# A change to a kernel

A Trainium2 kernel in raw Bass. Each change is traced through the code before it is run; then its result is given, and at the end why.

## The inputs

From the reference program:

~~~python
D_MODEL = 1024
BATCH = 1
SEQ = 256
DEPTH = 2
GRID_W = 64
CTX_LEN = 256
N_MIXERS = 4
Q_BLOCK = 128
ROPE_BASE = 10000.0
EPS = 1e-6
NEG_INF = -1e30
GQA_HEADS = 16
GQA_KV_HEADS = 4
GQA_HEAD_DIM = 64
MLA_HEADS = 16
MLA_NOPE_DIM = 64
MLA_ROPE_DIM = 32
MLA_V_DIM = 64
MLA_Q_LORA = 384
MLA_KV_LORA = 256
DIFF_HEADS = 8
DIFF_HEAD_DIM = 64
NA_HEADS = 16
NA_HEAD_DIM = 64
NA_ROWS = 8
NA_COLS = 16
NA_QROWS = Q_BLOCK // GRID_W
FFN_DIM = 2816
N_EVEN = (DEPTH + 1) // 2
N_ODD = DEPTH // 2
MIX_WIDTH = 1024
A_GROUPS = 4
A_GROUP_DIM = 128
A_WIDTH = A_GROUPS * A_GROUP_DIM
CHUNK = 128
SGU_LN_EPS = 1e-5
B_HEADS = 8
B_HEAD_DIM = 64
B_WIDTH = B_HEADS * B_HEAD_DIM
DECAY_LORA = 64
ICLR_LORA = 64
GATE_LORA = 128
B_IN = 3 * B_WIDTH + DECAY_LORA + ICLR_LORA + GATE_LORA
RWKV_GN_EPS = 64e-5
IN0 = 2 * A_WIDTH + B_IN
C_HEADS = 8
C_KV_HEADS = 2
C_GROUP = C_HEADS // C_KV_HEADS
C_HEAD_DIM = 64
C_WIDTH = C_HEADS * C_HEAD_DIM
KV_WIDTH = C_KV_HEADS * C_HEAD_DIM
N_BRANCH = 3
def setup_inputs(seed=0):
    out = dict(first_inputs(seed))
    for name, value in second_inputs(seed + 1).items():
        if name != "x":
            out[name + "_2"] = value
    return out
def setup_inputs(seed=0):
    import zlib
    import numpy as np
    out = dict(_drawn_inputs(seed))
    spreads = {}
    factors = {'norm1_g': 5.851,
     'gqa_q_norm_g': 8.0,
     'gqa_k_norm_g': 8.0,
     'mla_q_norm_g': 8.0,
     'mla_kv_norm_g': 8.0,
     'rwkv_w2_2': 4.327,
     'nsa_cmp_pos_k_2': 19.951,
     'moe_router_b_2': 3.997,
     'sgu_ln_b_2': 7.167,
     'rwkv_gn_b_2': 2.767}
    for name, (base, spread) in spreads.items():
        noise = np.random.default_rng([zlib.crc32(name.encode()), seed]).standard_normal(out[name].shape)
        drawn = base * np.exp(spread * noise) if base else spread * noise
        out[name] = jnp.asarray(drawn.astype(out[name].dtype))
    for name, factor in factors.items():
        out[name] = (out[name] * factor).astype(out[name].dtype)
    return out
~~~

## The kernel

This version passes the check below. Parts that the changes do not touch are left out, as marked.

~~~python
import math
from contextlib import ExitStack
import numpy as np
import concourse.bass as bass
from concourse import mybir
F32 = mybir.dt.float32
F32R = mybir.dt.float32r
ALU = mybir.AluOpType
ACT = mybir.ActivationFunctionType
AX = mybir.AxisListType.X
SQRT = "sqrt_and_others"
SLOT = 2048
# ... lines 13 to 16 left out
CAP = 128
CRW = 1536
EPW = 33 * 8
class Signals:
    def __init__(self, nc, ctx, known):
        self.nc, self.ctx, self.known = nc, ctx, known
        self.sems, self.n, self.events = {}, {}, {}
# ... lines 24 to 27 left out
    def did(self, name, *events):
        self.n[name] = self.n.get(name, 0) + 1
        for ev in events:
            assert ev not in self.events, ev
            self.events[ev] = (name, self.n[name])
        return self.sem(name), 1
# ... lines 34 to 39 left out
    def at(self, *ev):
        if self.known is None:
            return None, 1
        return self.known[ev]
    def last(self, name):
        return name, self.n[name]
class Lane:
    def __init__(self, e, S):
        self.e, self.S, self.past = e, S, {}
    def wait_ge(self, name, v):
        if name is not None and self.past.get(name, 0) < v:
            self.e.wait_ge(self.S.sem(name), v)
            self.past[name] = v
    def mm(self, out, lhsT, rhs, start, stop):
        return self.e.matmul(out, lhsT, rhs, start=start, stop=stop)
# ... lines 55 to 58 left out
    def transpose(self, out, in_, ident):
        return self.e.transpose(out, in_, ident)
    def act(self, out, in_, func, **kw):
        return self.e.activation(out, in_, func, **kw)
    def stt(self, out, in0, s, in1, op0, op1):
        return self.e.scalar_tensor_tensor(out=out, in0=in0, scalar=s, in1=in1, op0=op0, op1=op1)
    def tt(self, out, in0, in1, op):
        return self.e.tensor_tensor(out, in0, in1, op)
    def ts(self, out, in0, s1, s2, op0, op1=None):
        if op1 is None:
            return self.e.tensor_scalar(out, in0, s1, None, op0)
        return self.e.tensor_scalar(out, in0, s1, s2, op0, op1)
    def cp(self, out, in_):
        return self.e.tensor_copy(out, in_)
    def recip(self, out, in_):
        return self.e.reciprocal(out, in_)
    def rmax(self, out, in_, negate=None):
# ... lines 76 to 88 left out
        self.chunk, self.unit, self.at, self.cn, self.ends = chunk, unit, at, cn, False
# ... lines 90 to 138 left out
        c, at, _, fill = self.units[u]
# ... lines 140 to 172 left out
def consts():
# ... lines 174 to 179 left out
    for half in range(2):
# ... lines 181 to 191 left out
        half = rot // 2
# ... lines 193 to 232 left out
    pos = np.arange(256, dtype=np.float32)
# ... lines 234 to 257 left out
def layout():
# ... lines 259 to 274 left out
    def ffn_up(names, idx, tiles, after=None):
# ... lines 276 to 311 left out
    for half in range(2):
# ... lines 313 to 333 left out
    place = {"w2": ("rwkv_w2_2", 64, 0), "a2": ("rwkv_a2_2", 64, 64), "g2": ("rwkv_g2_2", 128, 0)}
    taken = 0
    for n, m in enumerate(RWKV_ORDER):
# ... lines 337 to 339 left out
        for which, f in low[taken:{3: 4, 4: 9, 5: 12}.get(n, taken)]:
            name, rows, at = place[which]
# ... lines 342 to 355 left out
    for j in range(4):
        for q, c0 in enumerate((1304, 1816, 2328)):
# ... lines 358 to 390 left out
def pipeline(n, stages):
    for i in range(n + len(stages) - 1):
        for lag, f in enumerate(stages):
# ... lines 394 to 400 left out
def rows3(ap, n):
    return ap.rearrange("p (a n) -> p a n", n=n)
# ... lines 403 to 421 left out
def program(nc, ctx, known):
    S = Signals(nc, ctx, known)
    did, at, landed, last = S.did, S.at, S.landed, S.last
# ... lines 425 to 429 left out
    def sb(name, cols, dt=F32):
        return ctx.enter_context(nc.sbuf_tensor(name, [128, cols], dt))
# ... lines 432 to 437 left out
    def over(name, of, col, cols, dt=F32):
        return nc.alloc_sbuf_tensor_at(name, [128, cols], dt, offset=base[of] + 4 * col)
    x = home("x", 4096)[:, :].rearrange("p (j n) -> p j n", n=512)
    h = home("h", 4096)[:, :].rearrange("p (j n) -> p j n", n=512)
    R1, R2 = home("R1", 12288), home("R2", 12288)
    CR, C0, VEC = sb("CR", CRW), sb("C0", C0W), sb("VEC", 704)
# ... lines 444 to 447 left out
    RQ = sb("RQ", 64)[:, :].rearrange("p (i n) -> p i n", n=16)
    FLAG = ctx.enter_context(nc.sbuf_tensor("FLAG", [128, 1], mybir.dt.int32))
    ring = sb("ring", RING * SLOT)
    WHI, WLO = sb("WHI", UNITS * UNIT, F32R), sb("WLO", UNITS * UNIT, F32R)
# ... lines 452 to 463 stand in the diff
    HID = [over("HID%d" % i, "R1", 5632 * i, 5632, F32R)[:, :].rearrange("p (j n) -> p j n", n=256) for i in range(2)]
    ps = [ctx.enter_context(nc.psum_tensor("ps%d" % i, [128, 512], F32)) for i in range(8)]
    ident, ones, blk = C0[:, 0:128], C0[:, 128:256], C0[:, 256:384]
    MEANS = {1024: C0[:, 384:385], 384: C0[:, 385:386], 256: C0[:, 386:387]}
    HALF_MEAN, HALF_SUM, PARTS = C0[:, 387:389], C0[:, 389:391], C0[:, 391:395]
    SQ = R2[:, 11264:12288].rearrange("p (a n) -> p a n", a=2)
    SQP = R2[:, 11264:12288]
# ... lines 471 to 481 left out
    def take(pe, label, freed):
        i = turn_of.pop(0)
        turn_of.append(i)
        if i in freed_by:
            pe.wait_ge(*at(*freed_by[i]))
        freed_by[i] = freed
        bank_of[label] = i
        S.events["bank", label] = i
        return ps[i]
# ... lines 491 to 494 left out
    def bank(*label):
        return ps[known["bank", label] if known else 0]
    def hi_units(a, units):
        for u in units:
# ... lines 499 to 504 left out
            a.act(WHI[:, o:o + UNIT], src, ACT.Copy).then_inc(*did("w_hi", ("hi", u)))
    def lo_units(e, units):
        for u in units:
            c, col, _, _ = F.units[u]
            o = (u % UNITS) * UNIT
            e.wait_ge(*at("hi", u))
            src = ring[:, (c % RING) * SLOT + col:(c % RING) * SLOT + col + UNIT]
            e.tt(WLO[:, o:o + UNIT], src, WHI[:, o:o + UNIT], ALU.subtract).then_inc(
                *did("w_lo", ("lo", u)))
    def split_of(p, o=0):
        return WHI[:, p.at:p.at + p.cn], WLO[:, p.at:p.at + p.cn]
    def raw_of(p, rows=slice(0, 128)):
        b = (p.chunk % RING) * SLOT + p.at
        return ring[rows, b:b + p.cn]
    def closes(p, *events):
        if p.ends:
            events = events + ((("unit", p.unit) if p.unit is not None else ("raw", p.chunk)),)
        return events
    def project_group(pe, st, g, label, freed, N, X, needs):
        b = take(pe, label, freed)
        K = len(st.groups[g])
        for k, [(_, _, p)] in enumerate(st.groups[g]):
            pe.wait_ge(*at("lo", p.unit))
# ... lines 528 to 530 left out
            events = closes(p, *([label] if k == K - 1 else []))
            if events:
                m.then_inc(*did("group", *events))
# ... lines 534 to 577 left out
        nb = n["N"] // 128
# ... lines 579 to 583 left out
        nb = NORM[c]["N"] // 128
        v.wait_ge(*at("root", c))
        v.recip(RT[:, 0:nb], ROOT[:, 0:nb]).then_inc(*did("recip", ("rt", c)))
    def spread_pe(pe, c, col=0):
# ... lines 588 to 591 left out
        for i in range(n["N"] // 128):
            t = pe.mm(b[:, 128 * i:128 * i + 128], RT[:, col + i:col + i + 1].broadcast_to([128, 128]), ident, True, True)
        t.then_inc(*did("spread", ("rs", c)))
# ... lines 595 to 639 left out
    def norm_pool(g, c):
        n = NORM[c]
        for k in range(n["tiles"]):
            if by_dve(c, k):
                continue
            for s, (o, w) in enumerate(n["segs"]):
                z = slice(n["t0"] + o, n["t0"] + o + w)
                g.wait_ge(*at("nh", c, k, s))
                if n["shift"]:
                    d = n["dst"](k)[:, o:o + w]
                    g.ts(d, d, n["shift"](k, s), None, ALU.add).then_inc(*did("pool_step"))
                    g.wait_ge(*last("pool_step"))
                g.tt(HLO[:, k, z], h[:, k, z], HHI[:, k, z], ALU.subtract).then_inc(*did("h_lo_pool", ("nl", c, k, s)))
# ... lines 653 to 671 left out
    def double_pe(pe):
# ... lines 673 to 677 left out
        t.then_inc(*did("spread", ("rs_x",)))
# ... lines 679 to 684 left out
    def gains_dve(v):
# ... lines 686 to 689 left out
        v.ts(GF[:, 1:16:2], g, 1.0 / 1024, None, ALU.mult).then_inc(*did("start"))
# ... lines 691 to 720 left out
    def project_block(pe, st, groups, needs, step=None):
        bs = [take(pe, label, freed) for label, freed, _, _ in groups]
        K = len(st.groups[0])
        for k in range(K):
            for ev in needs(k):
                pe.wait_ge(*at(*ev))
            for i, (label, _, N, X) in enumerate(groups):
                [(_, _, p)] = st.groups[i][k]
                pe.wait_ge(*at("lo", p.unit))
                m = pe.mm3(bs[i][:, 0:N], split_of(p), X(k), k == 0, k == K - 1)
                events = closes(p, *([label] if k == K - 1 else []))
                if events:
                    m.then_inc(*did("group", *events))
    def normed(c):
        return lambda k: [("nl", c, k, s) for s in range(len(NORM[c]["segs"]))]
    def ada_out_dve(v, layer, m):
# ... lines 737 to 741 left out
        v.tt(o, bank("ada", layer, m)[:, 0:16].rearrange("p (j s) -> p j s", s=2), bias, ALU.add).then_inc(
            *did("mod", ("mod0", layer, m)))
        if m in (1, 4):
# ... lines 745 to 748 left out
            v.stt(go, o, 1.0, gb, ALU.add, ALU.mult).then_inc(*did("mod", ("mod", layer, m)))
# ... lines 750 to 760 left out
        for kk, p in enumerate(pieces):
# ... lines 762 to 790 left out
        for kk in range(2):
# ... lines 792 to 817 left out
        for half in range(2):
# ... lines 819 to 828 left out
    def residual_dve(v, key, j, t0, N, gates, needs=()):
# ... lines 830 to 833 left out
        if gates is None:
            v.tt(x[:, j, t0:t0 + N], b[:, 0:N], x[:, j, t0:t0 + N], ALU.add).then_inc(*did("x", ("x", key, j)))
# ... lines 836 to 843 left out
    def out_pe(pe, key, st, N, X, needs, c, before=None):
# ... lines 845 to 855 left out
    def out_dve(v, key, st, t0, N, gates, c, nxt, needs=(), norm_needs=(), after=None):
# ... lines 857 to 864 left out
    def out_act(a, st, c, nxt, after=None):
# ... lines 866 to 877 left out
    class Ffn:
# ... lines 879 to 897 left out
        def up_dve(self, v, j, half):
# ... lines 899 to 903 left out
            v.stt(u3[:, :, 1:256], p3[:, :, 0:255], V("ffn_conv_w", (self.layer, 0), c), u3[:, :, 1:256],
                  ALU.mult, ALU.add).then_inc(*did("conv_taps"))
            v.wait_ge(*last("conv_taps"))
            v.stt(u3[:, :, 0:255], p3[:, :, 1:256], V("ffn_conv_w", (self.layer, 2), c), u3[:, :, 0:255],
                  ALU.mult, ALU.add).then_inc(*did("conv_taps", ("tap", self.key, j, half)))
# ... lines 909 to 919 left out
        def part_pool(self, g, j):
            g.wait_ge(*at("hid_hi", self.key, j))
            g.tt(HID[1][:, j, :], self.u(j, 0), HID[0][:, j, :], ALU.subtract).then_inc(
# ... lines 923 to 977 left out
    def down0_pe(pe):
        st = L["down0"]
        for half in range(2):
            bs = [take(pe, ("group", "down0", 4 * half + j), ("x", "down0", 4 * half + j)) for j in range(4)]
            for k in range(22):
                pe.wait_ge(*at("d_lo", half, k))
                for j, [(_, _, p)] in enumerate(st.groups[22 * half + k]):
                    pe.wait_ge(*at("lo", p.unit))
# ... lines 986 to 995 left out
    def down0_order(st, parts, units, finish, step=None):
        for half in range(2):
# ... lines 998 to 1017 left out
    def d_low(v, half, k):
        v.wait_ge(*at("d_hi", half, k))
        v.tt(DLO[:, k % 2, :], ffn0.hid[:, k, :], DHI[:, k % 2, :], ALU.subtract).then_inc(*did("d_lo", ("d_lo", half, k)))
    def down0_act(a):
        def step(half, k):
            if half and k in (4, 7, 10, 13):
                square_act(a, 2, k // 3 - 1)
# ... lines 1025 to 1043 left out
    class Attention:
# ... lines 1045 to 1060 left out
        def max_dve(self, v, i):
# ... lines 1062 to 1066 left out
            for z in range(2):
                v.rmax(m[:, nq * z:nq * z + nq], rows3(bank("S", self.key, i, z)[:, :], 128 * nk), negate=True).then_inc(
# ... lines 1069 to 1079 left out
        def exp_act(self, a, i):
# ... lines 1081 to 1083 left out
            if i >= 2:
                a.wait_ge(*at("turned", self.key, i - 2))
# ... lines 1086 to 1092 left out
        def normalise_dve(self, v, i):
# ... lines 1094 to 1101 left out
            t.then_inc(*did("softmax", ("weights", self.key, i)))
        def turn_pe(self, pe, i):
            pr, q0, nq, nk = self.items[i]
            bs = [take(pe, ("T", self.key, i, z), ("pt", self.key, i, z)) for z in range(2)]
            pe.wait_ge(*at("weights", self.key, i))
# ... lines 1107 to 1111 left out
            t.then_inc(*did("turned", ("turned", self.key, i)))
        def copy(self, e, i, z):
            e.wait_ge(*at("turned", self.key, i))
# ... lines 1115 to 1144 left out
        def low_pool(self, g, pr):
            g.wait_ge(*at("att_hi", self.key, pr))
            g.tt(self.parts(pr)[1], self.out(pr), self.parts(pr)[0], ALU.subtract).then_inc(
# ... lines 1148 to 1168 left out
    def gqa_spread_pe(pe, m):
# ... lines 1170 to 1175 left out
        t.then_inc(*did("spread", ("gks", m)))
# ... lines 1177 to 1181 left out
    def gqa_pe(pe):
        st, steps = L["gqa_in"], L["ada0"]
        project_block(pe, st, [(("gq", m), ("gsq", m), 512, hx(0, 512)) for m in GQA_ORDER[:4]], normed(0))
        after = [[(gqa_sum_pe, 8), (gqa_sum_pe, 9), (gqa_sum_pe, 0), (gqa_sum_pe, 1), (gqa_rope_pe, 0), (gqa_rope_pe, 1)],
                 [(gqa_spread_pe, 8), (gqa_spread_pe, 9), (gqa_sum_pe, 2), (gqa_rope_pe, 2)],
                 [(gqa_rope_pe, 8), (gqa_rope_pe, 9), (gqa_sum_pe, 3), (gqa_rope_pe, 3)],
                 [(gqa_sum_pe, 4), (gqa_rope_pe, 4)], [(ada_turn_pe, 2), (gqa_sum_pe, 5), (gqa_rope_pe, 5)],
                 [(gqa_sum_pe, 6), (gqa_rope_pe, 6)]]
# ... lines 1190 to 1199 left out
        for t4 in range(4):
            b = take(pe, ("gv", t4), ("gvt", t4))
            for k, p in enumerate(pieces):
                pe.wait_ge(*at("lo", p.unit))
# ... lines 1204 to 1249 left out
    def gqa_rope_dve(v, m):
# ... lines 1251 to 1256 left out
        v.tt(d, d, t, ALU.add).then_inc(*did("qk", ("gfin", m)))
    def gqa_dve(v):
# ... lines 1259 to 1278 left out
        for t4 in range(4):
            v.wait_ge(*at("gv", t4))
            v.cp(gVT[:, t4, :], bank("gv", t4)[:, 0:256]).then_inc(*did("v_copy", ("gvt", t4)))
            if t4 == 0:
# ... lines 1283 to 1286 left out
                v.ts(RQ, RQ, 0.125, None, ALU.mult).then_inc(*did("qk", ("rq",)))
# ... lines 1288 to 1303 left out
    def attend_pe(pe, A, step=None):
# ... lines 1305 to 1314 left out
    def attend_act(a, A, step=None):
# ... lines 1316 to 1324 left out
    def attend_dve(v, A, step=None):
# ... lines 1326 to 1366 left out
    def mla_pe(pe):
# ... lines 1368 to 1387 left out
        def turned(hd):
# ... lines 1389 to 1401 left out
        for half in range(2):
# ... lines 1403 to 1457 left out
        for half in range(2):
# ... lines 1459 to 1671 left out
    def rwkv_in_dve(v):
        v.ts(OMK, VEC[:, vcols["rwkv_k_a_2", (0,)]:vcols["rwkv_k_a_2", (0,)] + 4], -1.0, 1.0, ALU.mult, ALU.add).then_inc(
            *did("kk", ("omk",)))
        def gate():
# ... lines 1676 to 1701 left out
            for g in range(4):
                v.wait_ge(*at("sg", g))
                sc = SQ[:, g % 2, 0:256]
# ... lines 1705 to 1729 left out
        def keys():
            for f in range(4):
                v.wait_ge(*at("pm", 4 + f))
                v.ts(KK[:, f, :], KP(f), V("rwkv_k_k_2", (0,), f), None, ALU.mult).then_inc(*did("kk", ("kk", f)))
            yield
            v.wait_ge(*at("kgain"))
            v.tt(PBm[:, 4:8, :], PBm[:, 4:8, :], KH, ALU.mult).then_inc(*did("kk", ("kp",)))
            v.wait_ge(*at("kroot"))
            v.ts(KRT, KRT, 1e-12, None, ALU.max).then_inc(*did("kk"))
            v.wait_ge(*last("kk"))
            v.recip(KRT, KRT).then_inc(*did("kk", ("krt",)))
            yield
            for i in range(2):
                fs = slice(2 * i, 2 * i + 2)
                v.wait_ge(*at("kks", i))
                v.tt(KK[:, fs, :], KK[:, fs, :], rows3(bank("kks", i)[:, :], 256), ALU.mult).then_inc(*did("kk", ("kk_n", i)))
            v.wait_ge(*last("kk"))
            v.tt(AA, AA, KK, ALU.mult).then_inc(*did("kk"))
        def exponents():
            v.wait_ge(*last("scan"))
            v.ts(MID, LL[:, :, :, 64], CE, None, ALU.mult)
            v.ts(NMID, LL[:, :, :, 64], -CE, None, ALU.mult).then_inc(*did("decay_mid", ("mid",)))
            v.tt(EC, LL[:, :, 0, 128], LL[:, :, 0, 64], ALU.subtract).then_inc(*did("decay_mid"))
            v.wait_ge(*last("decay_mid"))
            v.tt(EC, EC, LL[:, :, 1, 64], ALU.add).then_inc(*did("decay_mid", ("ec0",)))
            v.wait_ge(*last("kk"))
# ... lines 1756 to 1761 left out
    def rwkv_in_pool(g):
        def group(n, m):
# ... lines 1764 to 1766 left out
            g.tt(dif[n % 2], raw_t[n % 2][:, 0:256], raw_t[n % 2][:, 1:257], ALU.subtract).then_inc(*did("shift", ("dif", n)))
# ... lines 1768 to 1789 left out
    def solve_pe(pe):
        def product(c, gram, g):
            name, l, r, _, _ = gram
            lo, mid, hi = 128 * c, 128 * c + 64, 128 * c + 128
# ... lines 1794 to 1803 left out
        for c in range(2):
            lo, hi = 128 * c, 128 * c + 128
            for g in range(2):
# ... lines 1807 to 1811 left out
                t.then_inc(*did("turned", ("zt", c, g)))
# ... lines 1813 to 1935 left out
    def solve_dve(v):
# ... lines 1937 to 1941 left out
        v.wait_ge(*last("kk"))
# ... lines 1943 to 1954 left out
        def begin(c):
# ... lines 1956 to 1960 left out
            v.tt(MM, MB, row3(CR[:, 384:448], 8), ALU.mult).then_inc(*did("grams"))
# ... lines 1962 to 1964 left out
            v.tt(MZ, row3(UNIT64, 8), MM, ALU.subtract).then_inc(*did("grams", ("mz", c, 0, 0), ("mz", c, 0, 1)))
        begin(0)
        for c in range(2):
            for lv in range(1, 7):
                masked(c, *LATER[lv - 1])
                for g in range(2):
# ... lines 1971 to 1974 left out
                    v.tt(MX[:, gs, :], MX[:, gs, :], rows3(bank("lx", c, lv, g)[:, 0:256], 64), ALU.subtract).then_inc(
                        *did("levels", ("mx", c, lv, g)))
                    v.wait_ge(*at("lz", c, lv, g))
                    v.tt(MZ[:, gs, :], MZ[:, gs, :], rows3(bank("lz", c, lv, g)[:, 0:256], 64), ALU.subtract).then_inc(
# ... lines 1979 to 1986 left out
            v.cp(Y[:, :, lo_of(c):lo_of(c) + 128], rows3(bank("y", c)[:, :], 128)).then_inc(*did("grams", ("y", c)))
# ... lines 1988 to 1999 left out
    def solve_pool(g_):
# ... lines 2001 to 2008 left out
        for c in range(2):
            for lv in range(1, 6):
                for g in range(2):
# ... lines 2012 to 2015 left out
                    g_.tt(MM[:, gs, :], MB[:, gs, :], row3(CR[:, 384 + 64 * lv:448 + 64 * lv], 4), ALU.mult).then_inc(
# ... lines 2017 to 2026 left out
    def centre_dve(v, c):
        y = Y[:, :, of_chunk(c)]
        v.wait_ge(*at("om", c))
        v.stt(y, rows3(bank("om", c)[:, :], 128), -1.0 / 64, y, ALU.mult, ALU.add).then_inc(*did("outs", ("oc", c)))
# ... lines 2031 to 2045 left out
    def roots_pe(pe, c):
# ... lines 2047 to 2052 left out
        t.then_inc(*did("spread", ("ors", c)))
# ... lines 2054 to 2128 left out
    def rwkv_out_dve(v):
# ... lines 2130 to 2134 left out
        for c in range(2):
            v.wait_ge(*at("yh", 4 + c))
            v.tt(HLO[:, 4:8, of_chunk(c)], h[:, 4:8, of_chunk(c)], HHI[:, 4:8, of_chunk(c)], ALU.subtract).then_inc(
                *did("h_lo", ("yl", 4 + c)))
    def rwkv_out_pool(g):
        for k in range(4):
            g.wait_ge(*at("yh", k))
            g.tt(HLO[:, k, 0:256], h[:, k, 0:256], HHI[:, k, 0:256], ALU.subtract).then_inc(*did("h_lo_pool", ("yl", k)))
# ... lines 2143 to 2180 left out
    def glu_pool(g):
        for j in range(22):
            g.wait_ge(*at("hid_hi", "glu", j))
            g.tt(HID[1][:, j, :], sg_t[:, 2 + j % 2, :], HID[0][:, j, :], ALU.subtract).then_inc(
# ... lines 2185 to 2198 left out
    GV = GL.rearrange("p (q n) -> p q n", q=2)
# ... lines 2200 to 2205 left out
    def nsa_in_pe(pe):
# ... lines 2207 to 2211 left out
        for c in range(2):
            b = take(pe, ("nt", c), ("tok_n", c))
            for k, p in enumerate(pieces):
                pe.wait_ge(*at("lo", p.unit))
# ... lines 2216 to 2283 left out
    def nsa_in_act(a):
# ... lines 2285 to 2291 left out
        a.act(IDR, ident, ACT.Copy).then_inc(*did("masks"))
        a.act(MASKS[:, 0:128], CR[:, 640:768], ACT.Copy).then_inc(*did("masks"))
        a.act(MASKS[:, 128:256], CR[:, 640:768], ACT.Copy).then_inc(*did("masks"))
        a.act(MASKS[:, 256:286], CR[:, 1024:1054], ACT.Copy).then_inc(*did("masks"))
        a.act(MASKS[:, 288:544], CR[:, 768:1024], ACT.Copy).then_inc(*did("masks"))
        a.act(MASKS[:, 544:800], CR[:, 768:1024], ACT.Copy).then_inc(*did("masks", ("masks",)))
# ... lines 2298 to 2329 left out
    def nsa_rot_dve(v, i):
# ... lines 2331 to 2335 left out
        v.tt(dst, dst, TP[i % 2], ALU.add).then_inc(*did("qk", ("nrope", i)))
# ... lines 2337 to 2343 left out
    def compress_dve(v):
        for i in range(2):
            v.memset(ZP[i][:, :, 30:32], 0.0)
        for i, src in enumerate((KC, VC)):
# ... lines 2348 to 2353 left out
            pos = vcols[("nsa_cmp_pos_k_2", "nsa_cmp_pos_v_2")[i], (0,)]
# ... lines 2355 to 2359 left out
    def compress_out_dve(v):
        v.wait_ge(*at("z2", 0))
        v.cp(KCM, bank("z2", 0)[:, 0:30]).then_inc(*did("windows", ("cm", 0)))
        v.wait_ge(*at("z2", 1))
        v.cp(VCM[0:15, :], bank("z2", 1)[0:15, 0:128]).then_inc(*did("windows", ("cm", 1)))
    def conv_dve(v):
        v.memset(ZC[:, :, 0:2], 0.0).then_inc(*did("short_conv"))
        for j in range(4):
# ... lines 2368 to 2382 left out
            v.ts(o, ZC[:, j, 2:258], V("conv_w_2", (0, 2), j), None, ALU.mult).then_inc(*did("short_conv"))
            v.wait_ge(*last("short_conv"))
            v.stt(o, ZC[:, j, 1:257], V("conv_w_2", (0, 1), j), o, ALU.mult, ALU.add).then_inc(*did("short_conv"))
            v.wait_ge(*last("short_conv"))
            v.stt(o, ZC[:, j, 0:256], V("conv_w_2", (0, 0), j), o, ALU.mult, ALU.add).then_inc(*did("short_conv"))
            v.wait_ge(*last("short_conv"))
            v.tt(o, o, BG[:, j, :], ALU.mult).then_inc(*did("short_conv", ("cvout", j)))
    def conv_pool(g):
        for j in range(4):
            g.wait_ge(*at("oh", 4 + j))
            g.tt(HLO[:, 4 + j, 0:256], h[:, 4 + j, 0:256], HHI[:, 4 + j, 0:256], ALU.subtract).then_inc(
# ... lines 2394 to 2424 left out
    def nsa_max_dve(v, i):
# ... lines 2426 to 2437 left out
        t = v.ts(m[:, 0:4], m[:, 0:4], 0.125, None, ALU.mult)
        if tile == 0:
            for z in range(2):
                t = v.tt(zb3(nPB[0][:, 512 + 30 * z:542 + 30 * z], 15), zb3(bank("nS", i, z)[:, 256:286], 15),
                         col3(m[:, 4 + 2 * z:6 + 2 * z], 15), ALU.add)
        t.then_inc(*did("softmax", ("nmax", i)))
    def nsa_exp_act(a, i):
# ... lines 2445 to 2455 left out
        else:
            S.events["nexp", i] = S.events["nexpz", i, 1]
    def nsa_normalise_dve(v, i):
# ... lines 2459 to 2462 left out
        if tile == 0:
            v.tt(zb3(cm, 30), zb3(cm, 30), row3(CR[:, 1056:1086], 2), ALU.mult).then_inc(*did("softmax"))
# ... lines 2465 to 2467 left out
            v.ts(sm[:, 4:8], sm[:, 4:8], 1e-30, None, ALU.max).then_inc(*did("softmax"))
# ... lines 2469 to 2472 left out
        gates = GV[:, tile, 6 * pr:6 * pr + 6].rearrange("p (z c) -> p z c", c=3)[:, :, 1:3]
        t = v.tt(zb3(sm[:, 8:12], 2), zb3(sm[:, 8:12], 2), gates, ALU.mult)
        if tile == 0:
            gates = GV[:, :, 6 * pr:6 * pr + 6].rearrange("p q (z c) -> p z q c", c=3)[:, :, :, 0]
            t = v.tt(zb3(sm[:, 12:16], 2), zb3(sm[:, 12:16], 2), gates, ALU.mult)
# ... lines 2478 to 2483 left out
    def nsa_turn_pe(pe, i):
        tile, pb = i % 2, nPB[i % 2]
        pe.wait_ge(*at("nweights", i))
        for half in range(2):
            b = take(pe, ("nT", i, half), ("npt", i, half))
            for c in range(4):
                if tile == 0 and half:
                    t = pe.transpose(b[0:15, 128 * c:128 * c + 128], pb[:, 512 + 15 * c:527 + 15 * c], ident)
                else:
                    o = 512 * half + 128 * c
                    t = pe.transpose(b[:, 128 * c:128 * c + 128], pb[:, o:o + 128], ident)
            t.then_inc(*did("turned", ("nturned", i, half)))
    def nsa_copy(e, i, half):
        rows = slice(0, 15) if half and i % 2 == 0 else slice(0, 128)
# ... lines 2498 to 2501 left out
        t = e.act(d, s, ACT.Copy) if half else e.cp(d, s)
# ... lines 2503 to 2510 left out
        for half in range(2):
# ... lines 2512 to 2558 left out
    def nsa_pool(g):
        for f in range(4):
            g.wait_ge(*at("oh", f))
            g.tt(HLO[:, f, 0:256], h[:, f, 0:256], HHI[:, f, 0:256], ALU.subtract).then_inc(
                *did("h_lo_pool", ("ol", f)))
    def o_done(k):
        return [("ol", k)]
    W4 = R2[:, 9216:9600]
# ... lines 2567 to 2573 stand in the diff
    def H(k):
        return h[:, k, 256:512]
    def router_pe(pe):
        b = take(pe, ("router_t",), ("router_row",))
        for k, p in enumerate(L["router"]):
            pe.wait_ge(*at("w", p.chunk))
            pe.wait_ge(*at("nx", 10, k, 0))
            o = 32 * (k % 4)
            t = pe.mm(b[o:o + 32, 0:256], raw_of(p), H(k), k < 4, k >= 4)
# ... lines 2583 to 2589 stand in the diff
                if c + half == 0:
                    b = take(pe, ("router",), ("logits",))
                    pe.wait_ge(*at("d_cr", "moe"))
                    pe.wait_ge(*at("router_row"))
# ... lines 2594 to 2596 left out
        b = take(pe, ("place",), ("flag0",))
        pe.wait_ge(*at("two"))
        pe.wait_ge(*at("d_cr", "moe"))
        pe.mm(b[:, 0:8], before, mk[:, 0, :], True, True)
        pe.mm(b[:, 8:16], ones, mk[:, 0, :], True, False)
        pe.mm(b[:, 8:16], before, mk[:, 1, :], False, True)
        pe.mm(b[:, 16:24], ones, mk[:, 0, :], True, False)
        pe.mm(b[:, 16:24], ones, mk[:, 1, :], False, True).then_inc(*did("group", ("place",)))
    def router_act(a):
        a.wait_ge(*at("router_t"))
        a.act(LR, bank("router_t")[:, 0:256], ACT.Copy).then_inc(*did("tokens", ("router_row",)))
# ... lines 2608 to 2615 stand in the diff
        def step(op, *a, **kw):
            op(*a, **kw).then_inc(*did("route"))
            v.wait_ge(*last("route"))
        def top(src, oh, mcol):
            step(v.rmax, mcol, src)
            step(v.tt, oh, src, col3(mcol, 8), ALU.is_equal)
            step(v.tt, oh, oh, order8, ALU.mult)
            step(v.rmax, rm[:, 6:8], oh)
            step(v.tt, oh, oh, col3(rm[:, 6:8], 8), ALU.is_equal)
# ... lines 2625 to 2627 left out
        v.tt(lg, rows3(bank("router")[:, 0:16], 8), row3(RB, 2), ALU.add).then_inc(*did("route", ("logits",)))
        v.wait_ge(*last("route"))
        top(lg, oh1, rm[:, 0:2])
        step(v.stt, tmp, oh1, -1e30, lg, ALU.mult, ALU.add)
# ... lines 2632 to 2656 stand in the diff
    TOGETHER = ((0, 1), (2, 3), (4, 5), (6,), (7,))
    def set_of(e):
        return e // 2 if e < 6 else e - 3
    def up_group(e, nb, w):
# ... lines 2661 to 2663 left out
    def experts(up, scatter, gather, down):
        gather(0)
        for i in range(10):
            if i < 8:
                up(i)
# ... lines 2669 to 2676 stand in the diff
        if nb:
            turn(e, nb - 1)
        elif e:
            turn(e - 1, 2)
    def nothing(*a):
# ... lines 2682 to 2707 stand in the diff
            pe.wait_ge(*at("hdn", r, e, nb))
            for i in range(n):
                t = pe.transpose(b[:, 128 * i:128 * i + 128], HDN[:, nb % 2, 128 * i:128 * i + 128], ident)
            t.then_inc(*did("turned", ("hturned", r, e, nb)))
        def product(e, g, label, freed, parts, needs):
            b = take(pe, label, freed)
            K = len(st.groups[g])
            for k, cuts in enumerate(st.groups[g]):
                for ev in needs(k):
                    pe.wait_ge(*at(*ev))
                for o, n, p in cuts:
                    pe.wait_ge(*at("lo", p.unit))
                    m = pe.mm3(b[:, o:o + n], parts(k), split_of(p), k == 0, k == K - 1)
                    ev = closes(p, *([label] if k == K - 1 and o + n == cuts[-1][0] + cuts[-1][1] else []))
                    if ev:
                        m.then_inc(*did("group", *ev))
        def up(e):
            for nb in range(3):
# ... lines 2726 to 2735 stand in the diff
            for half in range(2):
                product(e, down_group(e, half), ("mdown", r, e, half), ("ylo", r, e, half),
                        lambda k: (HDP[e % 2][0][:, k, :], HDP[e % 2][1][:, k, :]),
                        lambda k: [("hlo", r, e, k // 4)])
        def scatter(n):
            es = TOGETHER[n]
            for e in es:
                pe.wait_ge(*at("pgt", r, e))
            for q in range(4):
                b = take(pe, ("sc", r, n, q), ("sx", r, n, q))
                for e in es:
                    pe.wait_ge(*at("ylo", r, e, q // 2))
                for i in range(2):
                    k = 2 * q + i
                    for e in es:
                        for part in YSP:
                            t = pe.mm(b[:, 256 * i:256 * i + 256], part[:, e % 2, 128 * k:128 * k + 128], PPT[:, e % 4, :],
                                      e == es[0] and part is YSP[0], e == es[-1] and part is YSP[1])
                t.then_inc(*did("group", ("sc", r, n, q)))
        experts(up, scatter, gather, down)
    def experts_act(a, r):
# ... lines 2757 to 2774 stand in the diff
            if e >= 2:
                a.wait_ge(*at("mdown", r, e - 2, 1))
            a.act(HDP[e % 2][0][:, 4 * nb:4 * nb + n, :], rows3(bank("ht", r, e, nb)[:, 0:128 * n], 128),
                  ACT.Copy).then_inc(*did("hid_hi", ("hhi", r, e, nb)))
        def up(e):
            for nb, (_, wd) in enumerate(BLOCKS):
                hi_units(a, st.ahead[up_group(e, nb, 0)])
                turn_after(e, nb, turn)
                hi_units(a, st.ahead[up_group(e, nb, 1)])
                a.wait_ge(*at("mup", r, e, nb, 0))
                if nb == 2 or e:
# ... lines 2786 to 2791 stand in the diff
            for half in range(2):
                hi_units(a, st.ahead[down_group(e, half)])
                a.wait_ge(*at("mdown", r, e, half))
                if e >= 2:
                    a.wait_ge(*at("sc", r, set_of(e - 2), 3))
                a.wait_ge(*at("pgt", r, e))
                a.act(YSP[0][:, e % 2, 512 * half:512 * half + 512], bank("mdown", r, e, half)[:, :], ACT.Copy,
                      scale=GP[:, e:e + 1]).then_inc(*did("y_out", ("yhi", r, e, half)))
        experts(up, nothing, gather, down)
    def experts_dve(v, r):
# ... lines 2802 to 2818 stand in the diff
            v.wait_ge(*at("hhi", r, e, nb))
            v.tt(lo, rows3(bank("ht", r, e, nb)[:, 0:128 * n], 128), hi, ALU.subtract).then_inc(
                *did("hid_lo_dve", ("hlo", r, e, nb)))
        def up(e):
# ... lines 2823 to 2830 stand in the diff
                if nb == 2 or e:
                    v.wait_ge(*at(*(("hturned", r, e, 0) if nb == 2 else ("hturned", r, e - 1, 2 if nb == 0 else 1))))
                v.tt(HDN[:, nb % 2, 0:wd], bank("mup", r, e, nb, 1)[:, 0:wd], SGS[:, nb % 2, 0:wd], ALU.mult).then_inc(
                    *did("hidden_dve", ("hdn", r, e, nb)))
        def down(e):
            if e == 7:
                turn(7, 2)
            for half in range(2):
                lo_units(v, st.ahead[down_group(e, half)])
                z = slice(512 * half, 512 * half + 512)
                v.wait_ge(*at("yhi", r, e, half))
                v.stt(YSP[1][:, e % 2, z], bank("mdown", r, e, half)[:, :], GP[:, e:e + 1], YSP[0][:, e % 2, z],
                      ALU.mult, ALU.subtract).then_inc(*did("y_lo", ("ylo", r, e, half)))
        def scatter(n):
            for q in range(4):
                xx = x[:, 2 * q:2 * q + 2, 256:512]
                v.wait_ge(*at("sc", r, n, q))
                if n:
                    v.wait_ge(*at("sx", r, n - 1, q))
                v.tt(xx, rows3(bank("sc", r, n, q)[:, :], 256), xx, ALU.add).then_inc(*did("x", ("sx", r, n, q)))
        experts(up, scatter, gather, down)
    def fullest(lane):
        lane.wait_ge(*at("flag"))
        return lane.e.value_load(FLAG[0:1, 0:1], min_val=0, max_val=256)
    def second_pass(lane, most, done, body):
        lane.wait_ge(*at(*done))
        start, seen = dict(S.n), dict(lane.past)
        with lane.e.If(most > CAP):
            body(lane, 1)
        lane.past = seen
        raised = [(name, n - start.get(name, 0)) for name, n in S.n.items() if n > start.get(name, 0)]
        if raised:
            with lane.e.Else():
                for name, n in raised:
                    lane.e.sem_inc(S.sem(name), n)
# ... lines 2866 to 3019 left out
    def vector(v):
# ... lines 3021 to 3023 left out
        v.cp(SCP[:, :, 0:2], rows3(SC, 2)).then_inc(*did("start", ("scp",)))
# ... lines 3025 to 3105 left out
    def sync(s):
        load_chunks(s, 0, L["cut", 0])
        s.wait_ge(*at("flag"))
# ... lines 3109 to 3136 left out
    for n, at, fills in F.pieces:
# ... lines 3138 to 3170 left out
~~~

## The check

Each version is built for the chip and then run in the instruction-level simulator with its race detector on. The run must end, and the outputs must be finite and agree with the reference within bounds. A version can fail by a data race, a semaphore race, a deadlock, NaN or inf, wrong values, a read of memory that it has not written, or a refusal by the build. The simulator fills memory that was never written with NaN and refuses most reads of bytes that still belong to an earlier tile.

## Change 1, to the kernel above

~~~diff
--- before.py
+++ after.py
@@ -452,12 +452,18 @@
     HHI = over("HHI", "R2", 7168, 4096, F32R)[:, :].rearrange("p (j n) -> p j n", n=512)
     HLO = over("HLO", "h", 0, 4096, F32R)[:, :].rearrange("p (j n) -> p j n", n=512)
     HHM = over("HHM", "R2", 8192, 2048, F32R)[:, :].rearrange("p (j n) -> p j n", n=256)
-    XSP = [over("XS" + n, "R1", 2048 * i, 2048, F32R)[:, :].rearrange("p (a k n) -> p a k n", a=2, k=8)
+    XSP = [over("XS" + n, "R1", 2048 * i, 2048, F32R)[:, :].rearrange("p (k n) -> p k n", k=8)
            for i, n in enumerate(("HI", "LO"))]
+    HTP = [over("HT" + n, "R1", 4096 + 2048 * i, 2048, F32R)[:, :].rearrange("p (c n) -> p c n", c=2)
+           for i, n in enumerate(("HI", "LO"))]
+    PPR = over("PPR", "R2", 0, 512, F32R)[:, :].rearrange("p (c n) -> p c n", c=2)
     HDP = [[over("HD%s%d" % (n, j), of, col + 1408 * i, 1408, F32R)[:, :].rearrange("p (k n) -> p k n", n=128)
             for i, n in enumerate(("HI", "LO"))] for j, (of, col) in enumerate((("R1", 8192), ("h", 0)))]
     PPT = over("PPT", "R2", 512, 1024, F32R)[:, :].rearrange("p (a n) -> p a n", n=256)
     YSP = [over("YS" + n, "R2", 3584 + 2048 * i, 2048, F32R)[:, :].rearrange("p (a n) -> p a n", n=1024)
+           for i, n in enumerate(("HI", "LO"))]
+    IDM = over("IDM", "R2", 7688, 128, F32R)[:, :]
+    GGP = [over("GG" + n, "R2", 7816 + 16 * i, 16, F32R)[:, :].rearrange("p (c n) -> p c n", c=2)
            for i, n in enumerate(("HI", "LO"))]
     DHI = over("DHI", "R2", 2048, 1024, F32R)[:, :].rearrange("p (a n) -> p a n", a=2)
     DLO = over("DLO", "R2", 3072, 1024, F32R)[:, :].rearrange("p (a n) -> p a n", a=2)
@@ -2567,7 +2573,6 @@
     lg, gg, mk, pos = (rows3(W4[:, 16 * i:16 * i + 16], 8) for i in range(4))
     oh1, oh2, tmp = (rows3(W4[:, 64 + 16 * i:80 + 16 * i], 8) for i in range(3))
     rm, RB = W4[:, 112:124], W4[:, 128:136]
-    HT = R1[:, 6144:8192].rearrange("p (c n) -> p c n", c=2)
     order8 = row3(CR[:, 384:392], 2)
     before, SEL8 = CR[:, 256:384], CR[:, 392:400]
     LR = R2[:, 9600:9856]
@@ -2583,7 +2588,7 @@
         t.then_inc(*did("group", ("router_t",), *closes(p)))
         for c in range(2):
             for half in range(2):
-                b = take(pe, ("ht", c, half), ("ht", c, half))
+                b = take(pe, ("ht", c, half), ("htlo", c, half))
                 for k in range(4):
                     t = pe.transpose(b[:, 128 * k:128 * k + 128], H(4 * half + k)[:, 128 * c:128 * c + 128], ident)
                 t.then_inc(*did("turned", ("ht_t", c, half)))
@@ -2608,8 +2613,8 @@
         for c in range(2):
             for half in range(2):
                 a.wait_ge(*at("ht_t", c, half))
-                a.act(HT[:, c, 512 * half:512 * half + 512], bank("ht", c, half)[:, :], ACT.Copy).then_inc(
-                    *did("tokens", ("ht", c, half)))
+                a.act(HTP[0][:, c, 512 * half:512 * half + 512], bank("ht", c, half)[:, :], ACT.Copy).then_inc(
+                    *did("tokens", ("hthi", c, half)))
         a.wait_ge(*at("gap"))
         a.act(rm[:, 2:4], rm[:, 2:4], ACT.Exp).then_inc(*did("exp", ("gap_exp",)))
     def router_dve(v):
@@ -2632,25 +2637,41 @@
         top(tmp, oh2, rm[:, 2:4])
         v.tt(mk, oh1, oh2, ALU.add).then_inc(*did("route", ("two",)))
         v.tt(rm[:, 2:4], rm[:, 2:4], rm[:, 0:2], ALU.subtract).then_inc(*did("route", ("gap",)))
+        tokens_low(v, 0)
         v.wait_ge(*at("place"))
         step(v.cp, pos, rows3(bank("place")[:, 0:16], 8))
-        places_dve(v, 0, 0)
+        for e in range(2):
+            places_dve(v, 0, e)
+        tokens_low(v, 1)
+        step(v.rmax, rm[:, 8:9], bank("place")[:, 16:24])
+        v.cp(FLAG[:, :], rm[:, 8:9]).then_inc(*did("flag", ("flag",), ("flag0",)))
+    def tokens_low(v, c):
+        for half in range(2):
+            z = slice(512 * half, 512 * half + 512)
+            v.wait_ge(*at("hthi", c, half))
+            v.tt(HTP[1][:, c, z], bank("ht", c, half)[:, :], HTP[0][:, c, z], ALU.subtract).then_inc(
+                *did("tokens_lo", ("htlo", c, half)))
+    def gates_dve(v):
+        def step(op, *a, **kw):
+            op(*a, **kw).then_inc(*did("route"))
+            v.wait_ge(*last("route"))
         v.wait_ge(*at("gap_exp"))
         step(v.ts, rm[:, 4:6], rm[:, 2:4], 1.0, None, ALU.add)
         step(v.recip, rm[:, 4:6], rm[:, 4:6])
         step(v.tt, rm[:, 2:4], rm[:, 2:4], rm[:, 4:6], ALU.mult)
         step(v.tt, oh1, oh1, col3(rm[:, 4:6], 8), ALU.mult)
         step(v.tt, oh2, oh2, col3(rm[:, 2:4], 8), ALU.mult)
-        v.tt(gg, oh1, oh2, ALU.add).then_inc(*did("route", ("weights",)))
-        step(v.rmax, rm[:, 8:9], bank("place")[:, 16:24])
-        v.cp(FLAG[:, :], rm[:, 8:9]).then_inc(*did("flag", ("flag",), ("flag0",)))
-    PP = R2[:, 0:512].rearrange("p (a c n) -> p a c n", a=2, c=2)
+        v.tt(gg, oh1, oh2, ALU.add).then_inc(*did("route", ("gates",)))
+        v.wait_ge(*at("gates_hi"))
+        v.tt(GGP[1], gg, GGP[0], ALU.subtract).then_inc(*did("route", ("weights",)))
     GP = R2[:, 7680:7688]
+    def of_pair(e):
+        return slice(128 * (e % 2), 128 * (e % 2) + 128)
     def places_dve(v, r, e):
         if e >= 2:
-            v.wait_ge(*at("gathered", r, e - 2))
+            v.wait_ge(*at("placed", r, e // 2 - 1))
         for c in range(2):
-            t = v.ts(PP[:, e % 2, c, :], CR[:, CAP * r:CAP * r + 128], pos[:, c, e:e + 1], mk[:, c, e:e + 1],
+            t = v.ts(PPR[:, c, of_pair(e)], CR[:, CAP * r:CAP * r + 128], pos[:, c, e:e + 1], mk[:, c, e:e + 1],
                      ALU.is_equal, ALU.mult)
         t.then_inc(*did("places", ("places", r, e)))
     SGS, HDN = rows3(R2[:, 1536:2560], 512), rows3(R2[:, 2560:3584], 512)
@@ -2669,8 +2690,8 @@
             for n, es in enumerate(TOGETHER):
                 if es[-1] == i - 2:
                     scatter(n)
-            if i + 1 < 8:
-                gather(i + 1)
+            if i in (1, 3, 5):
+                gather((i + 1) // 2)
             if 0 <= i - 1 < 8:
                 down(i - 1)
     def turn_after(e, nb, turn):
@@ -2682,26 +2703,29 @@
         pass
     def experts_pe(pe, r):
         st = L["moe", r]
-        def gather(e):
-            i = e % 2
-            pe.wait_ge(*at("places", r, e))
-            for c in range(2):
-                for half in range(2):
-                    pe.wait_ge(*at("ht", c, half))
-            for half in range(2):
-                b = take(pe, ("gx", r, e, half), ("xlo", r, e, half))
-                for k in range(4 * half, 4 * half + 4):
-                    for c in range(2):
-                        t = pe.mm(b[:, 128 * (k % 4):128 * (k % 4) + 128], HT[:, c, 128 * k:128 * k + 128],
-                                  PP[:, i, c, :], c == 0, c == 1)
-                t.then_inc(*did("group", ("gx", r, e, half)))
-            b = take(pe, ("pgt", r, e), ("pgt", r, e))
+        def gather(p):
+            for e in (2 * p, 2 * p + 1):
+                pe.wait_ge(*at("places", r, e))
+            for i, name in enumerate(("hi", "lo")):
+                for kk in range(4):
+                    b = take(pe, ("gx" + name, r, p, kk), ("x" + name, r, p, kk))
+                    for k in (2 * kk, 2 * kk + 1):
+                        for c in range(2):
+                            pe.wait_ge(*at("ht" + name, c, k // 4))
+                            t = pe.mm(b[:, 256 * (k % 2):256 * (k % 2) + 256], HTP[i][:, c, 128 * k:128 * k + 128],
+                                      PPR[:, c, :], c == 0, c == 1)
+                    t.then_inc(*did("group", ("gx" + name, r, p, kk)))
+        def spread(p):
             pe.wait_ge(*at("weights"))
-            for c in range(2):
-                pe.transpose(b[:, 128 * c:128 * c + 128], PP[:, i, c, :], ident)
-            for c in range(2):
-                t = pe.mm(b[:, 256:257], PP[:, i, c, :], gg[:, c, e:e + 1], c == 0, c == 1)
-            t.then_inc(*did("turned", ("gathered", r, e)))
+            for e in (2 * p, 2 * p + 1):
+                b = take(pe, ("pgt", r, e), ("pgt", r, e))
+                for c in range(2):
+                    pe.mm(b[:, 128 * c:128 * c + 128], PPR[:, c, of_pair(e)], IDM, True, True)
+                for c in range(2):
+                    for i in range(2):
+                        t = pe.mm(b[:, 256:258], PPR[:, c, of_pair(e)], GGP[i][:, c, 2 * p:2 * p + 2], c + i == 0, c + i == 2)
+                t.then_inc(*did("turned", ("gathered", r, e)))
+            S.events["placed", r, p] = S.events["gathered", r, 2 * p + 1]
         def turn(e, nb):
             n = BLOCKS[nb][1] // 128
             b = take(pe, ("ht", r, e, nb), ("hlo", r, e, nb))
@@ -2726,10 +2750,12 @@
                 for w in range(2):
                     product(e, up_group(e, nb, w), ("mup", r, e, nb, w),
                             ("silu_m", r, e, nb) if w == 0 else ("hdn", r, e, nb),
-                            lambda k: (XSP[0][:, e % 2, k, :], XSP[1][:, e % 2, k, :]),
-                            lambda k: [("xlo", r, e, k // 4)])
+                            lambda k: (XSP[0][:, k, of_pair(e)], XSP[1][:, k, of_pair(e)]),
+                            lambda k: [("xhi", r, e // 2, k // 2), ("xlo", r, e // 2, k // 2)])
                     if w == 0:
                         turn_after(e, nb, turn)
+                    elif nb == 0 and e % 2 == 0:
+                        spread(e // 2)
         def down(e):
             if e == 7:
                 turn(7, 2)
@@ -2757,18 +2783,24 @@
         st = L["moe", r]
         if r:
             hi_units(a, st.first)
-        def gather(e):
-            for half in range(2):
-                a.wait_ge(*at("gx", r, e, half))
-                if e >= 2:
-                    a.wait_ge(*at("mup", r, e - 2, 2, 1))
-                a.act(XSP[0][:, e % 2, 4 * half:4 * half + 4, :], rows3(bank("gx", r, e, half)[:, :], 128),
-                      ACT.Copy).then_inc(*did("x_hi", ("xhi", r, e, half)))
-            a.wait_ge(*at("gathered", r, e))
-            if e >= 4:
-                a.wait_ge(*at("sc", r, set_of(e - 4), 3))
-            a.act(PPT[:, e % 4, :], bank("pgt", r, e)[:, 0:256], ACT.Copy)
-            a.act(GP[:, e:e + 1], bank("pgt", r, e)[:, 256:257], ACT.Copy).then_inc(*did("gates", ("pgt", r, e)))
+        def gather(p):
+            if p:
+                a.wait_ge(*at("mup", r, 2 * p - 1, 2, 1))
+            for kk in range(4):
+                a.wait_ge(*at("gxhi", r, p, kk))
+                a.act(XSP[0][:, 2 * kk:2 * kk + 2, :], rows3(bank("gxhi", r, p, kk)[:, :], 256), ACT.Copy).then_inc(
+                    *did("x_hi", ("xhi", r, p, kk)))
+            if (r, p) == (0, 0):
+                a.act(IDM, ident, ACT.Copy)
+                a.wait_ge(*at("gates"))
+                a.act(GGP[0], gg, ACT.Copy).then_inc(*did("tokens", ("gates_hi",)))
+        def spread(p):
+            for e in (2 * p, 2 * p + 1):
+                a.wait_ge(*at("gathered", r, e))
+                if e >= 4:
+                    a.wait_ge(*at("sc", r, set_of(e - 4), 3))
+                a.act(PPT[:, e % 4, :], bank("pgt", r, e)[:, 0:256], ACT.Copy)
+                a.act(GP[:, e:e + 1], bank("pgt", r, e)[:, 256 + e % 2:257 + e % 2], ACT.Copy).then_inc(*did("gates", ("pgt", r, e)))
         def turn(e, nb):
             n = BLOCKS[nb][1] // 128
             a.wait_ge(*at("hturned", r, e, nb))
@@ -2786,6 +2818,8 @@
                     a.wait_ge(*at(*(("hdn", r, e, 0) if nb == 2 else ("hdn", r, e - 1, 2 if nb == 0 else 1))))
                 a.act(SGS[:, nb % 2, 0:wd], bank("mup", r, e, nb, 0)[:, 0:wd], ACT.Silu).then_inc(
                     *did("silu", ("silu_m", r, e, nb)))
+                if nb == 0 and e % 2 == 0:
+                    spread(e // 2)
         def down(e):
             if e == 7:
                 turn(7, 2)
@@ -2802,17 +2836,18 @@
         st = L["moe", r]
         if r:
             lo_units(v, st.first)
-        def places(e):
-            if (r, e) != (0, 0):
-                places_dve(v, r, e)
-        def gather(e):
-            i = e % 2
-            if e == 0:
-                places(0)
-            for half in range(2):
-                v.wait_ge(*at("xhi", r, e, half))
-                v.tt(XSP[1][:, i, 4 * half:4 * half + 4, :], rows3(bank("gx", r, e, half)[:, :], 128),
-                     XSP[0][:, i, 4 * half:4 * half + 4, :], ALU.subtract).then_inc(*did("x_lo", ("xlo", r, e, half)))
+        def gather(p):
+            if p:
+                v.wait_ge(*at("mup", r, 2 * p - 1, 2, 1))
+            elif r:
+                for e in range(2):
+                    places_dve(v, r, e)
+            for kk in range(4):
+                v.wait_ge(*at("gxlo", r, p, kk))
+                v.cp(XSP[1][:, 2 * kk:2 * kk + 2, :], rows3(bank("gxlo", r, p, kk)[:, :], 256)).then_inc(
+                    *did("x_lo", ("xlo", r, p, kk)))
+            if (r, p) == (0, 0):
+                gates_dve(v)
         def turn(e, nb):
             n = BLOCKS[nb][1] // 128
             hi, lo = (z[:, 4 * nb:4 * nb + n, :] for z in HDP[e % 2])
@@ -2823,8 +2858,8 @@
             for nb, (_, wd) in enumerate(BLOCKS):
                 lo_units(v, st.ahead[up_group(e, nb, 0)])
                 turn_after(e, nb, turn)
-                if nb == 1 and e < 7:
-                    places(e + 1)
+                if nb < 2 and e in (1, 3, 5):
+                    places_dve(v, r, e + 1 + nb)
                 lo_units(v, st.ahead[up_group(e, nb, 1)])
                 v.wait_ge(*at("silu_m", r, e, nb))
                 v.wait_ge(*at("mup", r, e, nb, 1))
~~~

### Trace

1. The hunks, in order.
 - Layout: XSP becomes `(k n)`, one pair of experts wide, still R1 0–4096. HTP is new at R1 4096–8192, PPR at R2 0–512, IDM at R2 7688–7816, GGP at R2 7816–7848.
 - HT is removed; the `ht` banks are now freed by `htlo`.
 - ACT writes HTP[0] and raises `hthi`.
 - router_dve gains `tokens_low` and places two experts; the gates move to `gates_dve`. PP becomes PPR, and the wait becomes `placed`.
 - `gather` runs per pair, at start and after up(1), up(3), up(5).
 - PE, ACT and DVE gather bodies are rewritten; `spread` is new on PE and ACT; DVE places move to odd e.

2. Extents in R2: PPR 0–512, PPT 512–1536, SGS 1536–2560, HDN 2560–3584, YSP 3584–7680, GP 7680–7688, IDM to 7816, GGP 7816+16+16 = 7848, W4 from 9216, LR 9600–9856. None of these overlap. In R1, XSP ends at 4096, HTP at 8192, and HDP[0] starts at 8192. HHI covers IDM (7168–11264), but W4 lies inside HHI too and is written earlier in the router. Other overlays are partly left out, so an unseen owner of R1 4096–6144 or of IDM's columns cannot be excluded.

3. Is HTP[0] written while HID[0] (R1 0–5632) is still read? ACT writes after `ht_t`, which PE raises after its earlier products. Pool's subtraction from HID feeds those products. The old HT already overwrote HID[1] under this same chain, which bounds both readers.

4. Router chain. PE transposes into an `ht` bank; ACT copies it and raises `hthi`; DVE waits `hthi`, computes `bank - HTP[0]` and raises `htlo`. ACT and DVE touch the bank in sequence, and PE's next `take` waits `htlo`, so no PSUM collision arises. One tensor input is PSUM, the other SBUF, which is legal. `tokens_low(v, 0)` stands before `at("place")`: ACT's `hthi` needs only `ht_t`, and PE's `place` needs `two`, raised already. DVE is not blocked in a cycle.

5. Does the first gather run out of banks? With eight in rotation, the router takes seven. The gather's eight takes then wait on things like `router_row`, `htlo`, `logits` and `flag0`. The four named are raised by router code, before DVE's `v.wait_ge(*at("gxlo", r, p, kk))`. ACT empties gxhi with no need of DVE. A shorter rotation would make gxlo wait `xhi`, which ACT raises before it waits `gates`. No loop appears.

6. Gate chain at (0,0). DVE finishes its four `xlo`, waits `gap_exp`, computes gg and raises `gates`. ACT finishes four `xhi`, writes IDM, waits `gates`, writes GGP[0] and raises `gates_hi`. DVE waits it, writes GGP[1] and raises `weights`. PE waits `weights` only inside `spread(0)`, after the products of up(0) nb 0, whose inputs need no gates. IDM carries no increment: is it covered? ACT is strict FIFO by the Trainium skill's PSUM page, and the GGP[0] act behind it on the same engine carries `gates_hi`; that leads through `weights` to PE. The existing PPT act before the GP act has this form as well.

7. Numerics and shapes of the gather. lhsT is HTP[i][:, c, 128k:128k+128], rhs is PPR[:, c, :] of 256 columns, so the output is [128 features, 256], placed at 256*(k%2); the last column is 511. c=0 starts and c=1 accumulates; the second k's start clears bank bits, but the first k's sum is already complete. PPR holds zeros and ones. So hi rows are copied exactly into XSP[0], lo rows into XSP[1], and hi plus lo reproduces the token. The old form rounded after the gather, with the same meaning. The product reads `[:, k, of_pair(e)]` and waits `k // 2`: k=7 waits kk=3, which covers k 6 and 7.

8. Spread. `PPR[:, c, of_pair(e)]` times IDM gives [slot, token] in columns 128c. Gate columns 256:258 take GGP[i][:, c, 2p:2p+2]; starts are at c+i==0 only, and stop at (1,1). The four terms are hi and lo for both chunks. The earlier transpose regions have finished accumulating, so clearing bits harms nothing. For e=3, p=1, columns 2 and 3 of gg are loaded, and ACT reads 256+1, expert 3. The two-column width is used consistently.

9. PPR reuse. For p=1, DVE in up(1) runs places(2) at nb=0 and places(3) at nb=1, both waiting `placed`(0) = `gathered`(r,1), raised in PE's up(0). PE's gather(0) precedes that spread in program order. PE's gather(1) after up(1) waits places 2 and 3. Last trip: places(6), (7) in up(5) wait `placed`(2), raised in up(4); gather(3) follows up(5). Every index 0–7 is written before it is read.

10. XSP reuse. gather(1) on ACT and on DVE waits `mup`(r,1,2,1), the last product reading pair 0. Does that wait starve unit splitting? ACT has already issued ahead for group (1,2,1), and DVE already waits this `mup` in up(1) before its next lo_units, so the issued units suffice. PE's gather then needs banks freed by actions of up(1), or at i=3 by scatter's `sx`, which DVE issues before its gather. down(0) takes afterwards and waits `xhi`. It runs through.

11. ACT spread placement. In up(0), after the nb=0 silu, ACT waits `gathered`, which PE raises after the w=1 product. ACT has issued both halves' units first; DVE's lo_units for them come before its own wait on `mup`. PE turn(e-1,2) for e=2 stands before w=1, and ACT's turn_after comes before that silu, so the orders match. PPT: e=4 waits sc set 0, scattered at i=3, while spread(2) is at i=4; e=6 waits set 1, scattered at i=5, used at i=6. down(0) needs `pgt`(0), which exists by then.

12. Pass r=1: DVE calls places 0 and 1 in gather(0) without a wait. It has passed r=0's `mdown` for expert 7, later on PE than spread(3). GGP, IDM and HTP keep their contents; no printed expert buffer overlaps them. The gate branch is r=0 only, so counts per branch stay consistent through `raised`.

13. Names: `at("ht", c, half)` no longer has a writer; the printed readers of it are gone. Event `("gates",)` is new; `assert ev not in self.events` would refuse a duplicate, and no printed line has one, though some lines are left out. `S.events["placed", ...]` follows the `nexp` form.

14. Weighing: nothing printed gives a fault. The riskiest new access is PE's read of IDM, closed by `gates_hi` through `weights`; next is ACT's overwrite of XSP, closed by `mup`(r, 2p-1, 2, 1). Remaining risk sits in unseen overlays and event names. The forecast is a pass.

Verdict before the run: it passes the check (chance of passing: 80 in 100).

### Result

The version passed the check. It also gave the right result on a Trainium2 chip.

## Why change 1 passed

A near version read memory that it had not written, or went out of bounds:

~~~text
RuntimeError: Attempt to read data for sbuf tensor R2 (id: 9) accessed memory that's potentially conflicting with
  - PPR_56 (line 439, 
~~~

From that version to this one (the hunks that bear on the fault; one other is left out):

~~~diff
--- before.py
+++ after.py
@@ -462,4 +462,7 @@
     PPT = over("PPT", "R2", 512, 1024, F32R)[:, :].rearrange("p (a n) -> p a n", n=256)
     YSP = [over("YS" + n, "R2", 3584 + 2048 * i, 2048, F32R)[:, :].rearrange("p (a n) -> p a n", n=1024)
+           for i, n in enumerate(("HI", "LO"))]
+    IDM = over("IDM", "R2", 7688, 128, F32R)[:, :]
+    GGP = [over("GG" + n, "R2", 7816 + 16 * i, 16, F32R)[:, :].rearrange("p (c n) -> p c n", c=2)
            for i, n in enumerate(("HI", "LO"))]
     DHI = over("DHI", "R2", 2048, 1024, F32R)[:, :].rearrange("p (a n) -> p a n", a=2)
@@ -2659,6 +2662,7 @@
         step(v.tt, oh1, oh1, col3(rm[:, 4:6], 8), ALU.mult)
         step(v.tt, oh2, oh2, col3(rm[:, 2:4], 8), ALU.mult)
-        v.tt(gg, oh1, oh2, ALU.add).then_inc(*did("route", ("weights",)))
-    PP = R2[:, 0:512].rearrange("p (c n) -> p c n", c=2)
+        v.tt(gg, oh1, oh2, ALU.add).then_inc(*did("route", ("gates",)))
+        v.wait_ge(*at("gates_hi"))
+        v.tt(GGP[1], gg, GGP[0], ALU.subtract).then_inc(*did("route", ("weights",)))
     GP = R2[:, 7680:7688]
     def of_pair(e):
@@ -2717,7 +2721,8 @@
                 b = take(pe, ("pgt", r, e), ("pgt", r, e))
                 for c in range(2):
-                    pe.transpose(b[:, 128 * c:128 * c + 128], PP[:, c, of_pair(e)], ident)
+                    pe.mm(b[:, 128 * c:128 * c + 128], PPR[:, c, of_pair(e)], IDM, True, True)
                 for c in range(2):
-                    t = pe.mm(b[:, 256:257], PP[:, c, of_pair(e)], gg[:, c, e:e + 1], c == 0, c == 1)
+                    for i in range(2):
+                        t = pe.mm(b[:, 256:258], PPR[:, c, of_pair(e)], GGP[i][:, c, 2 * p:2 * p + 2], c + i == 0, c + i == 2)
                 t.then_inc(*did("turned", ("gathered", r, e)))
             S.events["placed", r, p] = S.events["gathered", r, 2 * p + 1]
@@ -2786,4 +2791,8 @@
                 a.act(XSP[0][:, 2 * kk:2 * kk + 2, :], rows3(bank("gxhi", r, p, kk)[:, :], 256), ACT.Copy).then_inc(
                     *did("x_hi", ("xhi", r, p, kk)))
+            if (r, p) == (0, 0):
+                a.act(IDM, ident, ACT.Copy)
+                a.wait_ge(*at("gates"))
+                a.act(GGP[0], gg, ACT.Copy).then_inc(*did("tokens", ("gates_hi",)))
         def spread(p):
             for e in (2 * p, 2 * p + 1):
~~~

The place most easily broken is `spread`, which reads again the 0/1 placement matrix at the start of R2. `places_dve` writes it as `PPR[:, c, of_pair(e)]`, and the gather and `spread` both read it as PPR. The deciding line is `t = pe.mm(b[:, 256:258], PPR[:, c, of_pair(e)], GGP[i][:, c, 2 * p:2 * p + 2], c + i == 0, c + i == 2)`.

The near version kept `PP = R2[:, 0:512]...` and read those bytes through R2, in `pe.transpose(..., PP[:, c, of_pair(e)], ident)` and in the gate matmul. The message names sbuf tensor R2 as what is read and PPR_56 as the conflict. It names no instruction. The rule is the check's, shown by the message: bytes last written under one overlay are, for most reads, not readable under another name. What the near version would do on a chip: not run.

The new operands follow it too. IDM is written and read as IDM, GGP as GGP, and `gg` is written and read through R2, at columns outside PPR.

Order holds as well: the IDM copy precedes the GGP[0] copy on ACT, whose `gates_hi` leads through DVE to `weights`, for which PE waits. Within a pass, reuse of PPR waits for `placed`.

The trace in hindsight. The forecast was right. Steps 6, 8 and 9 carried it: the gate chain, the pair columns and the reuse of PPR, recounted as experts 2 and 3 in up(1) and 6 and 7 in up(5). The near version's risk was not named: step 9 checks when PPR is written and read, not under which tensor name. Step 14 put IDM's ordering first instead. Steps 2, 5 and 13 leaned on left-out lines (other overlays, the bank rotation, duplicate events); the run settles those doubts for this version.

To carry over. When a buffer is turned into a typed overlay on a larger tensor, check every remaining reader, not only the converted one, for access through the parent's name, and check that operands newly paired with it are likewise written under the name that is read.
